# A change to a kernel

A Trainium2 kernel in raw Bass for eight cores. Each change is traced through the code before it is run; then its result is given, and at the end why.

## The inputs

From the reference program:

~~~python
D_MODEL = 1024
BATCH = 8
SEQ = 2048
DEPTH = 4
DEC_BATCH = 128
DEC_SEQ = 8
PAST_LEN = 16384
PAGE_SIZE = 128
POOL_WINDOWS = (2, 4, 8, 16)
N_POOL_GROUPS = len(POOL_WINDOWS)
POOL_GROUP_DIM = D_MODEL // 8
WIDTH_A = N_POOL_GROUPS * POOL_GROUP_DIM
POOL_BUF = max(POOL_WINDOWS) - 1
CHUNK = 128
N_SGU_HEADS = 8
SGU_HEAD_DIM = D_MODEL // N_SGU_HEADS
WIDTH_B = N_SGU_HEADS * SGU_HEAD_DIM
D_FF = 4 * D_MODEL
D_IN = WIDTH_A + 2 * WIDTH_B + 2 * D_MODEL
EPS = 1e-6
kernel_name = "pool_sgu_gated_hybrid_step"
def setup_inputs(seed: int = 0) -> dict:
    key = jax.random.key(seed)
    ks = jax.random.split(key, 24)
    f32 = jnp.float32
    def nrm(k, shape, scale):
        return jax.random.normal(k, shape, f32) * scale
    return {
        "x_prompt": nrm(ks[0], (BATCH, SEQ, D_MODEL), 1.0),
        "x_sample": nrm(ks[1], (DEC_BATCH, DEC_SEQ, D_MODEL), 1.0),
        "state_pool": nrm(ks[2], (DEPTH, DEC_BATCH, POOL_BUF, WIDTH_A), 1.0),
        "w_in": nrm(ks[3], (DEPTH, D_MODEL, D_IN), D_MODEL ** -0.5),
        "w_pool_grp": nrm(ks[4], (DEPTH, N_POOL_GROUPS, POOL_GROUP_DIM, POOL_GROUP_DIM), POOL_GROUP_DIM ** -0.5),
        "pool_scale": 1.0 + nrm(ks[5], (DEPTH, WIDTH_A), 0.1),
        "w_spatial": nrm(ks[6], (DEPTH, N_SGU_HEADS, CHUNK, CHUNK), 0.1),
        "b_spatial": 1.0 + nrm(ks[7], (DEPTH, N_SGU_HEADS, CHUNK), 0.1),
        "ln_v_g": 1.0 + nrm(ks[8], (DEPTH, WIDTH_B), 0.05),
        "ln_v_b": nrm(ks[9], (DEPTH, WIDTH_B), 0.02),
        "w_branch_a": nrm(ks[10], (DEPTH, WIDTH_A, D_MODEL), WIDTH_A ** -0.5),
        "w_branch_b": nrm(ks[11], (DEPTH, WIDTH_B, D_MODEL), WIDTH_B ** -0.5),
        "w_out": nrm(ks[12], (DEPTH, D_MODEL, D_MODEL), D_MODEL ** -0.5),
        "w_up": nrm(ks[13], (DEPTH, D_MODEL, D_FF), D_MODEL ** -0.5),
        "w_down": nrm(ks[14], (DEPTH, D_FF, D_MODEL), D_FF ** -0.5),
        "g_pre_mix": 1.0 + nrm(ks[15], (DEPTH, D_MODEL), 0.05),
        "g_post_mix": 1.0 + nrm(ks[16], (DEPTH, D_MODEL), 0.05),
        "g_pre_ffn": 1.0 + nrm(ks[17], (DEPTH, D_MODEL), 0.05),
        "g_post_ffn": 1.0 + nrm(ks[18], (DEPTH, D_MODEL), 0.05),
    }
~~~

## The kernel

This version passes the check below. Parts that the changes do not touch are left out, as marked.

~~~python
import numpy as np
from collections import deque
from contextlib import ExitStack
import concourse.bass as bass
import concourse.mybir as mybir
from concourse.bass_utils import run_bass_kernel_spmd
F32 = mybir.dt.float32
BF16 = mybir.dt.bfloat16
I32 = mybir.dt.int32
AF = mybir.ActivationFunctionType
ALU = mybir.AluOpType
D = 1024
DIN = 4608
DFF = 4096
DEPTH = 4
NCORES = 8
SEQ = 2048
EPS = 1e-6
TMAX = 768
NTOK = SEQ + 128
BLOCKS = [(0, 768, False), (768, 768, False), (1536, 512, True)]
C_A, C_U, C_V, C_GA, C_GB = 0, 512, 1536, 2560, 3584
NSLOT = 4
SLOT_ELEMS = 4096
# ... lines 25 to 31 stand in the diff
class Sched:
    def __init__(self, nc, es):
        self.nc = nc
        self.es = es
        self.eng = {"pe": nc.tensor, "act": nc.scalar, "dve": nc.vector, "pool": nc.gpsimd, "sp": nc.sync}
        self.sems = {}
        self.val = {}
        self.seen = {e: {} for e in self.eng}
        self.lw = {}
# ... lines 41 to 52 left out
    def op(self, eng, reads, writes, emit, semkey=None, inc=1, extra=()):
        e = self.eng[eng]
        own = semkey if semkey is not None else eng
        deps = {}
        def add(d):
            if d is None:
                return
            k, v = d
            if k == eng and (eng == "pe" or not SAME_ENGINE_SYNC):
                return
            if deps.get(k, 0) < v:
                deps[k] = v
# ... lines 65 to 79 left out
        inst.then_inc(self.sems[own], inc)
        tick = (own, self.val[own])
# ... lines 82 to 89 left out
    def dma(self, reads, writes, out, in_):
        i = self.ring
        self.ring = (self.ring + 1) % NRING
        key = ("d", i)
        prev = (key, self.val[key])
        return self.op("sp", reads, writes, lambda e: e.dma_start(out=out, in_=in_), semkey=key, inc=16,
                       extra=(prev,) if prev[1] > 0 else ())
# ... lines 97 to 102 left out
def build():
    nc = bass.Bass("TRN2", target_bir_lowering=False)
    def din(name, shape):
        return nc.dram_tensor(name, shape, F32, kind="ExternalInput").ap()
    def dout(name, shape):
        return nc.dram_tensor(name, shape, F32, kind="ExternalOutput").ap()
# ... lines 109 to 116 left out
    ln_g = din("ln_g", [DEPTH, 1024])
    ln_b = din("ln_b", [DEPTH, 1024])
# ... lines 119 to 133 left out
    svs = dout("svs", [DEPTH, 128, D])
    es = ExitStack()
    with es:
        S = Sched(nc, es)
        def sb(name, shape, dt):
            return es.enter_context(nc.sbuf_tensor(name, shape, dt))
        hT = sb("hT", [128, 8, NTOK], BF16)
        R = sb("R", [128, 32 * TMAX], BF16)
        oT = sb("oT", [128, 6, 1024], F32)
        xin = [sb(f"xin{i}", [128, 1024], F32) for i in range(NX)]
        htok = [sb(f"htok{i}", [128, 1024], BF16) for i in range(2)]
        sqj = [sb(f"sqj{i}", [128, 1024], BF16) for i in range(2)]
        grow = [sb(f"grow{i}", [128, 1024], F32) for i in range(2)]
# ... lines 147 to 151 left out
        B3 = R[:, O_B3:O_B3 + 8 * TMAX].rearrange("p (i f) -> p i f", f=1024)
# ... lines 153 to 165 left out
        Cs = sb("Cs", [128, 8, 128], F32)
        bb16 = sb("bb16", [128, 1024], BF16)
        ident = sb("ident", [128, 128], F32)
        ident16 = sb("ident16", [128, 128], BF16)
        trilT = sb("trilT", [128, 128], F32)
        bmask = sb("bmask", [128, 128], F32)
        rep16 = sb("rep16", [128, 128], BF16)
        invcnt = sb("invcnt", [128, 4, 15], F32)
        atail = sb("atail", [128, 4, 15], F32)
# ... lines 175 to 181 stand in the diff
        nry = sb("nry", [128, 8], F32)
        nrt = sb("nrt", [128, 8], F32)
        ms = sb("ms", [128, 18], F32)
        vstats = sb("vstats", [128, 6, 2, 6], F32)
        vmv = sb("vmv", [128, 6, 2], F32)
        vrs = sb("vrs", [128, 8], F32)
        vnm = sb("vnm", [128, 8], F32)
        ps = [es.enter_context(nc.psum_tensor(f"ps{i}", [128, 512], F32)) for i in range(8)]
        st = {"rot": 0, "aux": 0, "sg": 0, "x": 0, "slot": 0, "alt": 0, "sqj": 0, "htok": 0}
        def nxt(name, n):
            v = st[name]
            st[name] = (v + 1) % n
            return v
# ... lines 195 to 201 left out
        def copy_op(eng, reads, writes, out, in_):
            if eng == "act":
                return S.op("act", reads, writes, lambda e: e.activation(out=out, in_=in_, func=AF.Copy))
            return S.op("dve", reads, writes, lambda e: e.tensor_copy(out=out, in_=in_))
# ... lines 206 to 211 left out
        def b3row(i, f0=0, n=1024):
            return span(O_B3 + i * 1024 + f0, O_B3 + i * 1024 + f0 + n)
        def aek(g, lo, hi):
            return span(O_AE + 2 * (g * AW + lo), O_AE + 2 * (g * AW + hi))
        def hk(t0, n):
            return [("hT", t) for t in range(t0 // 128, (t0 + n) // 128)]
        xfree = deque(range(NX))
        def xslot():
            v = xfree.popleft()
            return v, xin[v], ("xin", v)
        def xdone(slot):
# ... lines 223 to 232 stand in the diff
                for f in bgq.popleft():
                    f()
        def drain_bg():
            while bgq:
                for f in bgq.popleft():
                    f()
        class Steps:
            def __init__(self):
                self.at = {}
            def add(self, step, f):
                self.at.setdefault(step, []).append(f)
            def flush(self):
                if self.at:
                    bgq.extend(self.at.get(q, []) for q in range(max(self.at) + 1))
# ... lines 247 to 259 stand in the diff
        def release(slab):
            sfree.append(slab[0])
            pump()
# ... lines 263 to 268 left out
        def x_src(tile):
            return xs if tile == 16 else xp[128 * tile:128 * (tile + 1), :]
        def x_dst(tile):
            return ys if tile == 16 else yp[128 * tile:128 * (tile + 1), :]
        def proj_group(kc, lhs_fn, rhs_fn, reads, N, b=None, start=True, stop=True):
# ... lines 274 to 279 left out
                                    stop=(stop and k == kc - 1))
                return last
            S.op("pe", reads, [("ps", b)], emit)
# ... lines 283 to 288 stand in the diff
                 lambda e: e.activation(out=sqj[q][:, :], in_=oT[:, i, :], func=AF.Square, accum_out=dst))
        def newton(n, akeys, emit_a, dst, dkey):
            S.op("dve", akeys, ["nra"], emit_a)
# ... lines 292 to 304 left out
        def rsqrt(n, corr):
            keys = [("ssq", i) for i in range(n)]
            if corr:
                newton(n, keys + ["epsq"],
                       lambda e: e.scalar_tensor_tensor(out=nra[:, 0:n], in0=ssq[:, 0:n], scalar=1.0 / 1024.0,
                                                        in1=epsq[:, 0:n], op0=ALU.mult, op1=ALU.add), rr[:, 0:n], "rr")
            else:
                newton(n, keys,
                       lambda e: e.tensor_scalar(out=nra[:, 0:n], in0=ssq[:, 0:n], scalar1=1.0 / 1024.0, scalar2=EPS,
                                                 op0=ALU.mult, op1=ALU.add), rr[:, 0:n], "rr")
        def eps_term(tiles):
            n, t0 = len(tiles), tiles[0]
            S.op("dve", [("ms", t) for t in tiles], ["epsq"],
                 lambda e: e.tensor_scalar(out=epsq[:, 0:n], in0=ms[:, t0:t0 + n], scalar1=1.0 / 1024.0, scalar2=EPS,
                                           op0=ALU.mult, op1=ALU.add))
            S.op("dve", ["epsq"], ["epsq"],
                 lambda e: e.scalar_tensor_tensor(out=epsq[:, 0:n], in0=epsq[:, 0:n], scalar=EPS, in1=epsq[:, 0:n],
                                                  op0=ALU.mult, op1=ALU.mult))
        def make_h(i, norm, qh):
            okeys = [("oT", i, 0), ("oT", i, 1)]
            if norm:
                S.op("dve", okeys + ["rr", ("grow", 1)], [("htok", qh)],
                     lambda e: e.scalar_tensor_tensor(out=htok[qh][:, :], in0=oT[:, i, :], scalar=rr[:, i:i + 1],
                                                      in1=grow[1][:], op0=ALU.mult, op1=ALU.mult))
# ... lines 329 to 335 stand in the diff
                last = None
                for c in range(8):
# ... lines 338 to 345 stand in the diff
                def mk(i=i, q=q):
                    q["q"] = nxt("htok", 2)
                    make_h(i, norm, q["q"])
                P.add(at + pitch * i, mk)
                P.add(at + pitch * i + pitch, lambda tile=tile, q=q: trans_h(tile, q["q"]))
            return at + pitch * (len(tiles) - 1) + 3
        def init_steps(tiles):
            P = Steps()
            n = len(tiles)
            for i, tile in enumerate(tiles):
                P.add(i, lambda i=i, tile=tile: S.dma([], [("oT", i, 0), ("oT", i, 1)], oT[:, i, :], x_src(tile)))
                P.add(i + 5, lambda i=i: square_acc(i, ssq[:, i:i + 1], ("ssq", i)))
# ... lines 358 to 384 stand in the diff
                if kind == 0:
# ... lines 386 to 426 stand in the diff
            def ld_wsp():
                sl["wsp"] = xslot()
                S.dma([], [sl["wsp"][2]], sl["wsp"][1][:].rearrange("p (h s) -> p h s", h=8), w_sp[l].rearrange("h t s -> t h s"))
                sl["bsb"] = xslot()
                S.dma([], [sl["bsb"][2]], sl["bsb"][1][:], b_sp[l:l + 1, :].broadcast_to([128, 1024]))
                sl["bb"] = xslot()
                S.dma([], [sl["bb"][2]], sl["bb"][1][:], ln_b[l:l + 1, :].broadcast_to([128, 1024]))
                sl["wpg"] = xslot()
# ... lines 435 to 468 left out
            def cc(h0, samp):
# ... lines 470 to 483 left out
                else:
                    for hh in range(4):
                        S.op("dve", [("ps", b), sl["bsb"][2]], [("Cs", h0)],
                             lambda e, hh=hh: e.tensor_tensor(
# ... lines 488 to 498 left out
            P.add(10, lambda: cc(4, False))
            P.add(11, lambda: cc(0, True))
            P.add(12, lambda: cc(4, True))
# ... lines 502 to 515 stand in the diff
                _, stg_t, stk = stg_slot
                stg = stg_t[:, :].rearrange("p (a f) -> p a f", a=2)
                for hh in range(2):
                    S.dma([], [stk], stg[0:120, hh, :], sp_in[l, hh * 120:(hh + 1) * 120, :])
            def v_group(slab, half, i):
                slh, svh = slab
                issamp = samp and i == NT - 1
                b = proj_group(8, lambda k: hT[:, k, H + i * 128:H + (i + 1) * 128], lambda k: svh[:, k, :],
# ... lines 524 to 541 left out
            def samp_state():
                for hh in range(2):
# ... lines 544 to 551 left out
                    for g in range(4):
                        lo = SBASE + hh * 8 * 23
                        dst = aext[:, g, lo:lo + 8 * 23].rearrange("p (q r) -> p q r", r=23)[:, :, 0:15]
# ... lines 555 to 559 left out
            def a_stage(slab, n, n0, N):
                sl_a, sv_a = slab
                for j in range(4):
# ... lines 563 to 565 left out
                    if pe_ > n0:
                        S.op("act", [("ps", b)], aek(j, LD + n0, LD + pe_),
                             lambda e, b=b, j=j, pe_=pe_: e.activation(out=aext[:, j, LD + n0:LD + pe_],
                                                                      in_=ps[b][:, 0:pe_ - n0], func=AF.Copy))
                    if samp and n0 + N > npr:
                        o0 = npr - n0
                        dst = aext[:, j, SBASE:SBASE + 368].rearrange("p (q r) -> p q r", r=23)[:, :, 15:23]
                        S.op("act", [("ps", b)], aek(j, SBASE, SBASE + 368),
                             lambda e, b=b, dst=dst, o0=o0: e.activation(
                                 out=dst, in_=ps[b][:, o0:o0 + 128].rearrange("p (q r) -> p q r", r=8), func=AF.Copy))
# ... lines 576 to 582 stand in the diff
                         lambda e: e.activation(out=atail[:, :, :], in_=aext[:, :, npr + LD - 15:npr + LD], func=AF.Copy))
                if samp:
                    b = aux()
# ... lines 586 to 608 left out
            def pool_chain(g, seg, ta, tb, tk, t3x, t3k):
                kind, c0, L, n = seg
# ... lines 611 to 672 left out
            def u_group(slab, h, n, n0, N):
                sl, sv = slab
                hh = h % 4
                b = proj_group(8, lambda k: sv[:, k, hh * 128:(hh + 1) * 128], lambda k: hT[:, k, H + n0:H + n0 + N],
                               [("wslot", sl)] + hk(H + n0, N), N)
                S.op("act", [("ps", b)], chunk(O_B0, h, n0, N),
                     lambda e: e.activation(out=B0[:, h, n0:n0 + N], in_=ps[b][:, 0:N], func=AF.Gelu_apprx_tanh))
            def v_finish():
                for i in range(NT):
                    S.op("dve", [("vstats", i, 0), ("vstats", i, 1)], [("vmv", i)],
                         lambda e: e.bn_aggr(out=vmv[:, i, :], in_=vstats[:, i, :, :].rearrange("p a s -> p (a s)")))
                newton(NT, [("vmv", i) for i in range(NT)],
                       lambda e: e.tensor_scalar(out=nra[:, 0:NT], in0=vmv[:, 0:NT, 1], scalar1=EPS, scalar2=None, op0=ALU.add),
                       vrs[:, 0:NT], "vrs")
# ... lines 687 to 717 stand in the diff
                pe_ = min(n0 + N, npr)
                if pe_ > n0:
                    pq.extend(pooling(("p", n0, pe_ - n0, n)))
            if samp:
                samp_state()
                pq.extend(pooling(("s", 0, 8, 1)))
            def pool_ops(k):
                for _ in range(k):
                    if pq:
                        pq.popleft()()
            for half in range(2):
# ... lines 729 to 738 stand in the diff
            def wpg_stage(n, n0, N):
                for g in (3, 2, 1, 0):
                    ck = chunk(O_DT, g, n0, N)
                    b = proj_group(1, lambda k: wpg[:, g, :], lambda k: dT[:, g, n0:n0 + N], ["wpg"] + ck, N)
                    S.op("act", [("ps", b), "pcB"], ck,
                         lambda e, b=b, g=g: e.activation(out=dT[:, g, n0:n0 + N], in_=ps[b][:, 0:N], func=AF.Copy,
                                                          scale=pscol(l, g)))
            if l == 0 and bi == 0:
# ... lines 747 to 762 stand in the diff
                h4 = (h // 4) * 4
                def emit(e):
                    last = None
                    for ti, i in enumerate(tiles):
                        Wt = WsT if (samp and i == NT - 1) else WmT
                        last = e.matmul(ps[b][:, ti * 128:(ti + 1) * 128], lhsT=B3[:, i, h * 128:(h + 1) * 128],
                                        rhs=Wt[:, h, :], start=True, stop=True)
                    return last
                S.op("pe", [k for i in tiles for k in b3row(i, h * 128, 128)] + [("WmT", h4), ("WsT", h4)], [("ps", b)], emit)
                npt = len(tiles) - (1 if (samp and tiles[-1] == NT - 1) else 0)
                if npt > 0:
                    S.op("dve", [("ps", b), ("Cm", h4), "pcB"], [("ps", b)],
                         lambda e: e.scalar_tensor_tensor(
                             out=ps[b][:, 0:npt * 128].rearrange("p (a t) -> p a t", a=npt),
                             in0=ps[b][:, 0:npt * 128].rearrange("p (a t) -> p a t", a=npt),
                             scalar=lngcol(l, h), in1=Cm[:, h, :].unsqueeze(1).broadcast_to([128, npt, 128]),
                             op0=ALU.mult, op1=ALU.add))
                if npt < len(tiles):
                    S.op("dve", [("ps", b), ("Cs", h4), "pcB"], [("ps", b)],
                         lambda e: e.scalar_tensor_tensor(
                             out=ps[b][:, npt * 128:(npt + 1) * 128], in0=ps[b][:, npt * 128:(npt + 1) * 128],
                             scalar=lngcol(l, h), in1=Cs[:, h, :], op0=ALU.mult, op1=ALU.add))
                ck = chunk(O_B0, h, n0, N)
# ... lines 786 to 791 stand in the diff
            def gate(idx, key):
                j, n = jn[idx]
                n0, N = subs[n]
                jj = j % 4
                if idx % 8 == 0:
                    gsl[key] = take()
                sl, sv = gsl[key]
                b = proj_group(8, lambda k: sv[:, k, jj * 128:(jj + 1) * 128], lambda k: hT[:, k, H + n0:H + n0 + N],
# ... lines 800 to 819 left out
            def branch_b(idx):
# ... lines 821 to 826 left out
                q = sgq["b", idx]
                b = proj_group(8, lambda k: sv[:, k, jj * 128:(jj + 1) * 128], lambda k: B0[:, k, n0:n0 + N],
                               [("wslot", sl)] + chunks(O_B0, range(8), n0, N), N)
                S.op("dve", [("ps", b), ("sg", q)], [("ps", b)],
                     lambda e: e.tensor_tensor(out=ps[b][:, 0:N], in0=ps[b][:, 0:N], in1=sgring[q][:, 0:N], op=ALU.mult))
                ck = chunk(O_AE, j, n0, N)
                S.op("dve", [("ps", b)] + ck, ck,
# ... lines 834 to 854 stand in the diff
                sl, sv = slab
# ... lines 856 to 863 stand in the diff
            T = npr + (128 if samp else 0)
            NT = T // 128
            subs = [(0, 384), (384, T - 384)]
# ... lines 867 to 873 stand in the diff
                for jj in range(4):
                    j = s8 * 4 + jj
                    for n, (n0, N) in enumerate(subs):
                        b = proj_group(8, lambda k: sv[:, k, jj * 128:(jj + 1) * 128], lambda k: hT[:, k, H + n0:H + n0 + N],
                                       [("wslot", sl)] + hk(H + n0, N), N)
                        ck = chunk(0, j, n0, N)
                        S.op("act", [("ps", b)], ck,
                             lambda e: e.activation(out=fT[:, j, n0:n0 + N], in_=ps[b][:, 0:N], func=AF.Relu))
# ... lines 882 to 905 stand in the diff
                S.op("act", [("fs", i)], [("fs", i)],
                     lambda e: e.activation(out=rr[:, i:i + 1], in_=rr[:, i:i + 1], func=AF.Ln))
                S.op("act", [("fs", i)], [("fs", i), "rr"],
                     lambda e: e.activation(out=rr[:, i:i + 1], in_=rr[:, i:i + 1], func=AF.Exp, scale=-0.5))
            for half in range(2):
                banks = [bank() for _ in range(NT)]
# ... lines 912 to 937 stand in the diff
                for c0 in (C_A, C_V, C_V + 512, C_U, C_U + 512, C_GA):
                    slab_list.append((wview(w_in_l, c0, 512), 8, 512))
                slab_list.append((wview(w_ba[l], 0, 1024), 4, 1024))
                slab_list.append((wview(w_in_l, C_GA + 512, 512), 8, 512))
                for half in range(2):
                    slab_list.append((wview(w_in_l, C_GB + 512 * half, 512), 8, 512))
                    slab_list.append((wview(w_bb[l], 512 * half, 512), 8, 512))
                for half in range(2):
                    slab_list.append((wview(w_out[l], 512 * half, 512), 8, 512))
            for bi in range(3):
                for s8 in range(8):
                    slab_list.append((wview(w_up[l], 512 * s8, 512), 8, 512))
# ... lines 950 to 971 stand in the diff
        rp_slot = xslot()
        _, rp, rpk = rp_slot
        S.dma([], [rpk], rp[:, 0:128], c_rep)
        S.op("dve", [rpk], ["rep16"], lambda e: e.tensor_copy(out=rep16[:], in_=rp[:, 0:128]))
        xdone(rp_slot)
        pst_slot = xslot()
        _, pst, pstk = pst_slot
        S.dma([], [pstk], pst[0:32, 0:128], ln_g.rearrange("l (c p) -> (l c) p", p=128))
        S.dma([], [pstk], pst[32:48, 0:128], pool_scale.rearrange("l (c p) -> (l c) p", p=128))
        prep_done = {"v": False}
        def pcb():
# ... lines 983 to 986 left out
            xdone(pst_slot)
        def mark():
            prep_done["v"] = True
        bgq.append([pcb])
        prep_steps(0)
        bgq.append([mark])
        init_steps(blk_tiles[1])
# ... lines 994 to 1009 stand in the diff
_CONSTS = None
def _consts():
    global _CONSTS
    if _CONSTS is None:
# ... lines 1014 to 1027 left out
def kernel(x_prompt, x_sample, state_pool, w_in, w_pool_grp, pool_scale, w_spatial, b_spatial,
# ... lines 1029 to 1054 left out
    svs = np.concatenate([r[c]["svs"].reshape(DEPTH, 16, 8, D) for c in range(NCORES)], axis=1)
    return (y_prompt.astype(np.float32), y_sample.astype(np.float32), spp.astype(np.float32),
            sps.astype(np.float32), svs.astype(np.float32))
~~~

## The check

Each version is built for the chip and then run in the instruction-level simulator with its race detector on. The run must end, and the outputs must be finite and agree with the reference within bounds. A version can fail by a data race, a semaphore race, a deadlock, NaN or inf, wrong values, a read of memory that it has not written, or a refusal by the build. The simulator fills memory that was never written with NaN and refuses most reads of bytes that still belong to an earlier tile. The race detector takes semaphore waits and drains, with what follows from them, as order. Queue order serves between TensorE's matmuls and transposes, except in the row-tile case below; on another engine it does not order a compute instruction's write after an earlier compute instruction's read, whatever the distance. It also counts as data races, when nothing orders them, two engines on one PSUM bank and 32-partition quadrant, reads included; two matmuls from different row tiles of one tiling mode into one bank and quadrant; and two Pool instructions in which different Q7 cores both read or both write the same 16 partitions, the cores being counted from each operand's start partition. A wait on an engine's compute instruction covers its earlier compute instructions. Most reads of SBUF or PSUM bytes last written under another tensor's name are refused, padding included.

## Change 1, to the kernel above

~~~diff
--- before.py
+++ after.py
@@ -25,7 +25,7 @@
 ROT_BANKS = [0, 1, 2, 3, 4, 5]
 AUX_BANKS = [6, 7]
 NRING = 10
-NX = 5
+NX = 6
 GRAN = 32
 NSG = 5
 SAME_ENGINE_SYNC = True
@@ -175,7 +175,7 @@
         t3 = sb("t3", [128, 16], F32)
         t3p = sb("t3p", [128, 16], F32)
         ssq = sb("ssq", [128, 8], F32)
-        ssq2 = sb("ssq2", [128, 8], F32)
+        ssh = [sb(f"ssh{i}", [128, 8], F32) for i in range(2)]
         rr = sb("rr", [128, 8], F32)
         epsq = sb("epsq", [128, 8], F32)
         nra = sb("nra", [128, 8], F32)
@@ -223,10 +223,10 @@
             xfree.append(slot[0])
         bgq = deque()
         pace = {"rate": 0.0, "acc": 0.0}
-        def set_pace(groups):
-            pace["rate"] = len(bgq) / groups
+        def set_pace(total):
+            pace["rate"] = len(bgq) / total
             pace["acc"] = 0.0
-        def tick(weight=1.0):
+        def tick(weight):
             pace["acc"] += pace["rate"] * weight
             while bgq and pace["acc"] >= 1.0:
                 pace["acc"] -= 1.0
@@ -247,13 +247,14 @@
         slab_list = deque()
         sfree = deque(range(NSLOT))
         sready = deque()
-        def pump():
-            while sfree and slab_list:
+        def pump(limit=NSLOT, extra=()):
+            while sfree and slab_list and limit > 0:
+                limit -= 1
                 src_ap, kc, ncols = slab_list.popleft()
                 s = sfree.popleft()
                 dst = wslot[s][:, 0:kc * ncols].rearrange("p (k n) -> p k n", k=kc)
                 S.op("pool", [], [("wslot", s)], lambda e, dst=dst, src_ap=src_ap: e.dma_start(out=dst, in_=src_ap),
-                     semkey=("w", s), inc=16)
+                     semkey=("w", s), inc=16, extra=extra)
                 sready.append((s, dst))
         def take():
             return sready.popleft()
@@ -283,6 +284,17 @@
             return b
         def load_rows(which, kind, l):
             S.dma([], [("grow", which)], grow[which][:], g_all[kind][l:l + 1, :].broadcast_to([128, 1024]))
+        def evict_out(b, i, half):
+            q = nxt("sqj", 2)
+            S.op("act", [("ps", b)], [("sqj", q), ("ssh", half, i)],
+                 lambda e: e.activation(out=sqj[q][:, 0:512], in_=ps[b][:, 0:512], func=AF.Square,
+                                        accum_out=ssh[half][:, i:i + 1]))
+            S.op("dve", [("ps", b), ("grow", 0)], [("oT", i, half)],
+                 lambda e: e.tensor_tensor(out=oT[:, i, half * 512:(half + 1) * 512], in0=ps[b][:, 0:512],
+                                           in1=grow[0][:, half * 512:(half + 1) * 512], op=ALU.mult))
+        def sum_halves(n):
+            S.op("dve", [("ssh", h, i) for h in range(2) for i in range(n)], [("ssq", i) for i in range(n)],
+                 lambda e: e.tensor_tensor(out=ssq[:, 0:n], in0=ssh[0][:, 0:n], in1=ssh[1][:, 0:n], op=ALU.add))
         def square_acc(i, dst, dkey):
             q = nxt("sqj", 2)
             S.op("act", [("oT", i, 0), ("oT", i, 1)], [("sqj", q), dkey],
@@ -329,7 +341,7 @@
             else:
                 S.op("dve", okeys + [("grow", 1)], [("htok", qh)],
                      lambda e: e.tensor_tensor(out=htok[qh][:, :], in0=oT[:, i, :], in1=grow[1][:], op=ALU.mult))
-        def trans_h(tile, qh):
+        def trans_h(tile, qh, eng="act"):
             b = aux()
             pv = ps[b][:, :].bitcast(BF16).rearrange("p (c t) -> p c t", c=8)
             def emit(e):
@@ -338,8 +350,7 @@
                     last = e.transpose(out=pv[:, c, :], in_=htok[qh][:, c * 128:(c + 1) * 128], identity=ident16[:])
                 return last
             S.op("pe", [("htok", qh), "ident16"], [("ps", b)], emit)
-            S.op("act", [("ps", b)], [("hT", tile)],
-                 lambda e: e.activation(out=hT[:, :, tile * 128:(tile + 1) * 128], in_=pv, func=AF.Copy))
+            copy_op(eng, [("ps", b)], [("hT", tile)], hT[:, :, tile * 128:(tile + 1) * 128], pv)
         def h_steps(P, at, tiles, norm, pitch):
             for i, tile in enumerate(tiles):
                 q = {}
@@ -358,27 +369,21 @@
             P.add(n + 7, lambda: rsqrt(n, False))
             h_steps(P, n + 8, tiles, True, 1)
             P.flush()
-        def post1(i):
-            S.op("dve", [("oT", i, 0), ("oT", i, 1), "rr", ("grow", 0)], [("oT", i, 0), ("oT", i, 1)],
+        def post(i, tile, slot):
+            S.op("dve", [("oT", i, 0), ("oT", i, 1), "rr", slot[2]], [("oT", i, 0), ("oT", i, 1)],
                  lambda e: e.scalar_tensor_tensor(out=oT[:, i, :], in0=oT[:, i, :], scalar=rr[:, i:i + 1],
-                                                  in1=grow[0][:], op0=ALU.mult, op1=ALU.mult))
-        def post2(i, tile, slot):
-            S.op("dve", [("oT", i, 0), ("oT", i, 1), slot[2]], [("oT", i, 0), ("oT", i, 1)],
-                 lambda e: e.tensor_tensor(out=oT[:, i, :], in0=oT[:, i, :], in1=slot[1][:], op=ALU.add))
+                                                  in1=slot[1][:], op0=ALU.mult, op1=ALU.add))
             S.dma([("oT", i, 0), ("oT", i, 1)], [("xd", tile)], x_dst(tile), oT[:, i, :])
             xdone(slot)
         def xload(tile, first_x):
             slot = xslot()
             S.dma([] if first_x else [("xd", tile)], [slot[2]], slot[1][:], x_src(tile) if first_x else x_dst(tile))
             return slot
-        def boundary_steps(l, kind, tiles):
+        def boundary_steps(l, kind, tiles, more):
             n = len(tiles)
             P = Steps()
             slots = {}
             first_x = l == 0 and kind == 0
-            def rows():
-                load_rows(0, 1 if kind == 0 else 3, l)
-                load_rows(1, 2 if kind == 0 else 0, l if kind == 0 else l + 1)
             def ld(i):
                 slots[i] = xload(tiles[i], first_x)
             def stat(i):
@@ -386,41 +391,29 @@
                     square_acc(i, ms[:, tiles[i]:tiles[i] + 1], ("ms", tiles[i]))
                 else:
                     square_acc(i, ssq[:, i:i + 1], ("ssq", i))
-            P.add(0, rows)
+            def start():
+                sum_halves(n)
+                rsqrt(n, kind == 1)
+            ld(0)
+            ld(1)
+            if more:
+                P.add(0, lambda: load_rows(1, 2 if kind == 0 else 0, l if kind == 0 else l + 1))
             if kind == 1:
                 P.add(0, lambda: eps_term(tiles))
+            P.add(1, start)
+            p = 4
             for i in range(n):
-                P.add(i, lambda i=i: square_acc(i, ssq[:, i:i + 1], ("ssq", i)))
-            P.add(n + 1, lambda: rsqrt(n, kind == 1))
-            p = n + 2
-            for i in range(n):
-                P.add(p - 3 + 2 * i, lambda i=i: ld(i))
-                P.add(p + 2 * i, lambda i=i: post1(i))
-                P.add(p + 3 + 2 * i, lambda i=i: post2(i, tiles[i], slots[i]))
-                P.add(p + 6 + 2 * i, lambda i=i: stat(i))
-            if kind == 0:
-                h_steps(P, p + 5, tiles, False, 2)
-            else:
-                e = p + 6 + 2 * (n - 1)
+                if i >= 2:
+                    P.add(p - 6 + 2 * i, lambda i=i: ld(i))
+                P.add(p + 2 * i, lambda i=i: post(i, tiles[i], slots[i]))
+                if more:
+                    P.add(p + 3 + 2 * i, lambda i=i: stat(i))
+            if more and kind == 0:
+                h_steps(P, p + 1, tiles, False, 2)
+            elif more:
+                e = p + 3 + 2 * (n - 1)
                 P.add(e + 2, lambda: rsqrt(n, False))
-                h_steps(P, e + 3, tiles, True, 1)
-            P.flush()
-        def last_steps(l, tiles):
-            n = len(tiles)
-            P = Steps()
-            slots = {}
-            def ld(i):
-                slots[i] = xload(tiles[i], False)
-            P.add(0, lambda: load_rows(0, 3, l))
-            P.add(0, lambda: eps_term(tiles))
-            for i in range(n):
-                P.add(i, lambda i=i: square_acc(i, ssq[:, i:i + 1], ("ssq", i)))
-            P.add(n + 1, lambda: rsqrt(n, True))
-            p = n + 2
-            for i in range(n):
-                P.add(p - 3 + 2 * i, lambda i=i: ld(i))
-                P.add(p + 2 * i, lambda i=i: post1(i))
-                P.add(p + 3 + 2 * i, lambda i=i: post2(i, tiles[i], slots[i]))
+                h_steps(P, e + 4, tiles, True, 2)
             P.flush()
         def prep_steps(l):
             sl = {}
@@ -502,14 +495,16 @@
             P.add(12, release_stage)
             P.flush()
         blk_tiles = [list(range(0, 6)), list(range(6, 12)), list(range(12, 17))]
-        def mix_phase(l, bi):
+        def mix_phase(l, bi, between=None):
             p0, npr, samp = BLOCKS[bi]
             T = npr + (128 if samp else 0)
             NT = T // 128
             subs = [(0, 384), (384, T - 384)]
             SBASE = LD + npr
             H = p0
-            set_pace(80)
+            W_A, W_V, W_U, W_GA, W_GB = 1.3, 0.15, 0.15, 1.4, 1.6
+            set_pace(8 * W_A + 2 * NT * W_V + 16 * W_U + 16 * W_GA + 15 * W_GB)
+            load_rows(0, 1, l)
             vs = xslot() if samp else None
             if samp:
                 stg_slot = xslot()
@@ -576,7 +571,7 @@
                         S.op("act", [("ps", b)], [anw[2]],
                              lambda e, b=b, j=j, o0=o0: e.activation(out=anw[1][:, j * 128:(j + 1) * 128], in_=ps[b][:, o0:o0 + 128],
                                                                      func=AF.Copy))
-                    tick()
+                    tick(W_A)
             def a_outputs():
                 if bi < len(BLOCKS) - 1:
                     S.op("act", [k for g in range(4) for k in aek(g, npr + LD - 15, npr + LD)], ["atail"],
@@ -687,31 +682,38 @@
                 S.op("dve", ["vrs"] + [("vmv", i) for i in range(NT)], ["vnm"],
                      lambda e: e.scalar_tensor_tensor(out=vnm[:, 0:NT], in0=vmv[:, 0:NT, 0], scalar=-1.0, in1=vrs[:, 0:NT],
                                                       op0=ALU.mult, op1=ALU.mult))
-                for i in range(NT):
-                    issamp = samp and i == NT - 1
-                    if issamp:
-                        S.op("act", [vs[2], "vrs", "vnm"], b3row(i),
-                             lambda e: e.activation(out=B3[:, i, :], in_=vs[1][:, :], func=AF.Identity,
-                                                    scale=vrs[:, i:i + 1], bias=vnm[:, i:i + 1]))
-                        S.op("act", [vs[2], "vrs", "vnm"], [vs[2]],
-                             lambda e: e.activation(out=vs[1][:, :], in_=vs[1][:, :], func=AF.Identity,
-                                                    scale=vrs[:, i:i + 1], bias=vnm[:, i:i + 1]))
-                        for (src, op) in ((ln_g, ALU.mult), (ln_b, ALU.add)):
-                            row = xslot()
-                            _, rt, rk = row
-                            S.dma([], [rk], rt[:], src[l:l + 1, :].broadcast_to([128, 1024]))
-                            S.op("dve", [vs[2], rk], [vs[2]],
-                                 lambda e, rt=rt, op=op: e.tensor_tensor(out=vs[1][:, :], in0=vs[1][:, :], in1=rt[:], op=op))
-                            xdone(row)
-                        S.dma([vs[2]], [("svs", l)], svs[l], vs[1][:, :])
-                        xdone(vs)
-                    else:
-                        S.op("dve", b3row(i) + ["vrs", "vnm"], b3row(i),
-                             lambda e: e.tensor_scalar(out=B3[:, i, :], in0=B3[:, i, :], scalar1=vrs[:, i:i + 1],
-                                                       scalar2=vnm[:, i:i + 1], op0=ALU.mult, op1=ALU.add))
+                for i in range(NT - 1 if samp else NT):
+                    S.op("dve", b3row(i) + ["vrs", "vnm"], b3row(i),
+                         lambda e: e.tensor_scalar(out=B3[:, i, :], in0=B3[:, i, :], scalar1=vrs[:, i:i + 1],
+                                                   scalar2=vnm[:, i:i + 1], op0=ALU.mult, op1=ALU.add))
+            def samp_v():
+                i = NT - 1
+                S.op("act", [vs[2], "vrs", "vnm"], b3row(i),
+                     lambda e: e.activation(out=B3[:, i, :], in_=vs[1][:, :], func=AF.Identity,
+                                            scale=vrs[:, i:i + 1], bias=vnm[:, i:i + 1]))
+            def samp_out():
+                i = NT - 1
+                S.op("act", [vs[2], "vrs", "vnm"], [vs[2]],
+                     lambda e: e.activation(out=vs[1][:, :], in_=vs[1][:, :], func=AF.Identity,
+                                            scale=vrs[:, i:i + 1], bias=vnm[:, i:i + 1]))
+                rows = []
+                for src in (ln_g, ln_b):
+                    row = xslot()
+                    S.dma([], [row[2]], row[1][:], src[l:l + 1, :].broadcast_to([128, 1024]))
+                    rows.append(row)
+                return rows
+            def samp_out2(rows):
+                for row, op in zip(rows, (ALU.mult, ALU.add)):
+                    S.op("dve", [vs[2], row[2]], [vs[2]],
+                         lambda e, row=row, op=op: e.tensor_tensor(out=vs[1][:, :], in0=vs[1][:, :], in1=row[1][:], op=op))
+                    xdone(row)
+                S.dma([vs[2]], [("svs", l)], svs[l], vs[1][:, :])
+                xdone(vs)
             slab = take()
             for n, (n0, N) in enumerate(subs):
                 a_stage(slab, n, n0, N)
+                if n == 0 and between is not None:
+                    between()
             release(slab)
             pq = deque()
             for n, (n0, N) in enumerate(subs):
@@ -729,10 +731,10 @@
                 slab = take()
                 for i in range(NT):
                     v_group(slab, half, i)
-                    pool_ops(3)
+                    pool_ops(3 if samp else 2)
                     if half == 0 and i == 2:
                         a_outputs()
-                    tick()
+                    tick(W_V)
                 release(slab)
             pool_ops(len(pq))
             v_finish()
@@ -747,16 +749,6 @@
                 while not prep_done["v"]:
                     for f in bgq.popleft():
                         f()
-            for half in range(2):
-                slab = take()
-                for hh in range(4):
-                    h = half * 4 + hh
-                    for n, (n0, N) in enumerate(subs):
-                        u_group(slab, h, n, n0, N)
-                        tick()
-                    if h >= 6:
-                        wpg_stage(h - 6, subs[h - 6][0], subs[h - 6][1])
-                release(slab)
             def spatial(h, n, n0, N):
                 tiles = list(range(n0 // 128, (n0 + N) // 128))
                 b = bank()
@@ -786,6 +778,21 @@
                 S.op("dve", [("ps", b)] + ck, ck,
                      lambda e: e.tensor_tensor(out=B0[:, h, n0:n0 + N], in0=B0[:, h, n0:n0 + N],
                                                in1=ps[b][:, 0:N], op=ALU.mult))
+            SLAG = 6
+            for idx in range(16):
+                h, n = idx // 2, idx % 2
+                if idx % 8 == 0:
+                    slab = take()
+                u_group(slab, h, n, *subs[n])
+                tick(W_U)
+                if idx % 8 == 7:
+                    release(slab)
+                if samp and idx == SLAG - 1:
+                    samp_v()
+                if idx in (9, 11):
+                    wpg_stage((idx - 9) // 2, *subs[(idx - 9) // 2])
+                if idx >= SLAG:
+                    spatial((idx - SLAG) // 2, (idx - SLAG) % 2, *subs[(idx - SLAG) % 2])
             jn = [(j, n) for j in range(8) for n in range(2)]
             sgq = {}
             gsl = {}
@@ -834,21 +841,26 @@
                      lambda e: e.tensor_tensor(out=B2[:, j, n0:n0 + N], in0=B2[:, j, n0:n0 + N], in1=ps[b][:, 0:N], op=ALU.add))
                 if idx % 8 == 7:
                     release(gsl["bb"])
-            for idx in range(19):
+            rows = None
+            for idx in range(18):
                 if idx < 16:
                     gate(idx, "a")
-                if idx >= 2 and idx - 2 < 16:
+                if idx < SLAG:
+                    q = 16 - SLAG + idx
+                    spatial(q // 2, q % 2, *subs[q % 2])
+                if idx >= 2:
                     branch_a(idx - 2)
-                    tick()
-                if idx >= 3:
-                    spatial(jn[idx - 3][0], jn[idx - 3][1], *subs[jn[idx - 3][1]])
+                    tick(W_GA)
+                if samp and idx == 9:
+                    rows = samp_out()
+                if samp and idx == 14:
+                    samp_out2(rows)
             for idx in range(18):
                 if idx < 16:
                     gate(idx, "b")
-                    tick()
                 if idx >= 2:
                     branch_b(idx - 2)
-                    tick()
+                    tick(W_GB)
             drain_bg()
             for half in range(2):
                 slab = take()
@@ -856,8 +868,7 @@
                 for i in range(NT):
                     b = proj_group(8, lambda k: B2[:, k, i * 128:(i + 1) * 128], lambda k: sv[:, k, :],
                                    [("wslot", sl)] + chunks(O_AE, range(8), i * 128, 128), 512)
-                    S.op("act", [("ps", b)], [("oT", i, half)],
-                         lambda e: e.activation(out=oT[:, i, half * 512:(half + 1) * 512], in_=ps[b][:, 0:512], func=AF.Copy))
+                    evict_out(b, i, half)
                 release(slab)
         def ffn_phase(l, bi):
             p0, npr, samp = BLOCKS[bi]
@@ -867,7 +878,8 @@
             H = p0
             final = l == DEPTH - 1 and bi == 2
             tiles = blk_tiles[bi]
-            set_pace(58)
+            load_rows(0, 3, l)
+            set_pace(64 + 3 * NT * 1.35 - 3)
             for s8 in range(8):
                 slab = take()
                 sl, sv = slab
@@ -882,24 +894,12 @@
                         S.op("dve", ck, ck,
                              lambda e: e.tensor_tensor(out=fT[:, j, n0:n0 + N], in0=fT[:, j, n0:n0 + N],
                                                        in1=fT[:, j, n0:n0 + N], op=ALU.mult))
-                        tick()
+                        tick(1.0)
                 release(slab)
-            drain_bg()
             xs_slots = {}
-            if final:
-                load_rows(0, 3, l)
-                eps_term(tiles)
-                for i in range(NT):
-                    xs_slots[i] = xload(tiles[i], False)
-            def half_stat(i, half):
-                q = nxt("sqj", 2)
-                dst, dkey = (ssq, "ssq") if half == 0 else (ssq2, "ssq2")
-                S.op("act", [("oT", i, half)], [("sqj", q), (dkey, i)],
-                     lambda e: e.activation(out=sqj[q][:, 0:512], in_=oT[:, i, half * 512:(half + 1) * 512],
-                                            func=AF.Square, accum_out=dst[:, i:i + 1]))
             def finish_scale(i):
-                S.op("dve", [("ssq", i), ("ssq2", i)], [("fs", i)],
-                     lambda e: e.tensor_tensor(out=ssq[:, i:i + 1], in0=ssq[:, i:i + 1], in1=ssq2[:, i:i + 1], op=ALU.add))
+                S.op("dve", [("ssh", 0, i), ("ssh", 1, i)], [("fs", i)],
+                     lambda e: e.tensor_tensor(out=ssq[:, i:i + 1], in0=ssh[0][:, i:i + 1], in1=ssh[1][:, i:i + 1], op=ALU.add))
                 S.op("dve", [("fs", i), "epsq"], [("fs", i)],
                      lambda e: e.scalar_tensor_tensor(out=rr[:, i:i + 1], in0=ssq[:, i:i + 1], scalar=1.0 / 1024.0,
                                                       in1=epsq[:, i:i + 1], op0=ALU.mult, op1=ALU.add))
@@ -912,26 +912,27 @@
                 for ks in range(4):
                     slab = take()
                     sl, sv = slab
+                    if half == 0 and ks == 3:
+                        drain_bg()
+                        if final:
+                            eps_term(tiles)
+                            for i in range(NT):
+                                xs_slots[i] = xload(tiles[i], False)
                     for i in range(NT):
                         proj_group(8, lambda k: fT[:, ks * 8 + k, i * 128:(i + 1) * 128], lambda k: sv[:, k, :],
                                    [("wslot", sl)] + chunks(0, range(ks * 8, ks * 8 + 8), i * 128, 128), 512,
                                    b=banks[i], start=(ks == 0), stop=(ks == 3))
+                        if half == 0 and ks < 3:
+                            tick(1.35)
                         if ks == 3:
-                            b = banks[i]
-                            S.op("act", [("ps", b)], [("oT", i, half)],
-                                 lambda e: e.activation(out=oT[:, i, half * 512:(half + 1) * 512], in_=ps[b][:, 0:512],
-                                                        func=AF.Copy))
-                            if final:
-                                half_stat(i, half)
-                                if half == 1:
-                                    finish_scale(i)
-                                    if i > 0:
-                                        post1(i - 1)
-                                        post2(i - 1, tiles[i - 1], xs_slots[i - 1])
+                            evict_out(banks[i], i, half)
+                            if final and half == 1:
+                                finish_scale(i)
+                                if i > 0:
+                                    post(i - 1, tiles[i - 1], xs_slots[i - 1])
                     release(slab)
             if final:
-                post1(NT - 1)
-                post2(NT - 1, tiles[NT - 1], xs_slots[NT - 1])
+                post(NT - 1, tiles[NT - 1], xs_slots[NT - 1])
         for l in range(DEPTH):
             w_in_l = w_in[l]
             for bi in range(3):
@@ -950,22 +951,34 @@
                 for half in range(2):
                     for ks in range(4):
                         slab_list.append((wview(w_down[l, 1024 * ks:1024 * (ks + 1), :], 512 * half, 512), 8, 512))
-        pump()
+        S.dma([], [("oT", 0, 0), ("oT", 0, 1)], oT[:, 0, :], x_src(0))
         S.dma([], ["ident"], ident[:], c_ident)
-        for i in range(2):
+        load_rows(1, 0, 0)
+        for i in range(1, 6):
             S.dma([], [("oT", i, 0), ("oT", i, 1)], oT[:, i, :], x_src(i))
-        load_rows(1, 0, 0)
-        for i in range(2, 6):
-            S.dma([], [("oT", i, 0), ("oT", i, 1)], oT[:, i, :], x_src(i))
+        pump(1, (S.lw[("oT", 0, 0)],))
+        pump(NSLOT, (S.lw[("oT", 5, 0)],))
         S.op("dve", ["ident"], ["ident16"], lambda e: e.tensor_copy(out=ident16[:], in_=ident[:]))
+        def first_scale(i):
+            square_acc(i, ssq[:, i:i + 1], ("ssq", i))
+            S.op("act", [("ssq", i)], [("fs", i)], lambda e: e.activation(out=rr[:, i:i + 1], in_=ssq[:, i:i + 1], func=AF.Ln,
+                                                                         bias=EPS, scale=1.0 / 1024.0))
+            S.op("act", [("fs", i)], [("fs", i), "rr"],
+                 lambda e: e.activation(out=rr[:, i:i + 1], in_=rr[:, i:i + 1], func=AF.Exp, scale=-0.5))
+        def first_h(i):
+            q = nxt("htok", 2)
+            okeys = [("oT", i, 0), ("oT", i, 1)]
+            S.op("dve", okeys + [("fs", i), ("grow", 1)], [("htok", q)],
+                 lambda e: e.scalar_tensor_tensor(out=htok[q][:, :], in0=oT[:, i, :], scalar=rr[:, i:i + 1],
+                                                  in1=grow[1][:], op0=ALU.mult, op1=ALU.mult))
+            trans_h(i, q, "dve")
         for i in range(6):
-            square_acc(i, ssq[:, i:i + 1], ("ssq", i))
-            S.op("act", [("ssq", i)], ["rr"], lambda e, i=i: e.activation(out=rr[:, i:i + 1], in_=ssq[:, i:i + 1], func=AF.Ln,
-                                                                         bias=EPS, scale=1.0 / 1024.0))
-            S.op("act", ["rr"], ["rr"], lambda e, i=i: e.activation(out=rr[:, i:i + 1], in_=rr[:, i:i + 1], func=AF.Exp, scale=-0.5))
-            q = nxt("htok", 2)
-            make_h(i, True, q)
-            trans_h(i, q)
+            first_scale(i)
+        for i in range(3):
+            first_h(i)
+        def second_part():
+            for i in range(3, 6):
+                first_h(i)
         S.dma([], ["trilT"], trilT[:], c_tril)
         S.dma([], ["bmask"], bmask[:], c_bmask)
         S.dma([], ["invcnt"], invcnt[:].rearrange("p g w -> p (g w)"), c_invcnt)
@@ -994,16 +1007,14 @@
         init_steps(blk_tiles[2])
         for l in range(DEPTH):
             for bi in range(3):
-                mix_phase(l, bi)
-                boundary_steps(l, 0, blk_tiles[bi])
+                mix_phase(l, bi, second_part if l == 0 and bi == 0 else None)
+                boundary_steps(l, 0, blk_tiles[bi], True)
             for bi in range(3):
                 if bi == 2 and l + 1 < DEPTH:
                     prep_steps(l + 1)
                 ffn_phase(l, bi)
-                if not (bi == 2 and l == DEPTH - 1) and not l == DEPTH - 1:
-                    boundary_steps(l, 1, blk_tiles[bi])
-                elif bi < 2:
-                    last_steps(l, blk_tiles[bi])
+                if l < DEPTH - 1 or bi < 2:
+                    boundary_steps(l, 1, blk_tiles[bi], l < DEPTH - 1)
         drain_bg()
         S.finish()
     return nc
~~~

### Trace

1. The hunks in order.
- `NX` 5 to 6: one more `xin` slot, [128,1024] fp32.
- `ssq2` becomes `ssh[0..1]`.
- `set_pace`/`tick` take weights.
- `pump` gains `limit` and `extra` (sems `("w", s)`).
- New `evict_out` (ACT Square from `ps[b]`, DVE multiply from `ps[b]` into `oT`) and `sum_halves`.
- `trans_h` gains an engine.
- `post1`/`post2` merge into `post`; `boundary_steps` absorbs `last_steps`; `ld(0)`, `ld(1)` run at once.
- `mix_phase`: `between`, weights, `load_rows(0, 1, l)` at the start.
- `v_finish` splits into `samp_v`, `samp_out`, `samp_out2`.
- `u_group` loop interleaves `spatial` with lag 6; `wpg_stage` at idx 9, 11.
- Gate loops reordered; output projection uses `evict_out`.
- `ffn_phase`: `load_rows(0, 3, l)` at the start, `drain_bg` moved to half 0, ks 3; `evict_out`; `finish_scale` reads `ssh`.
- Prologue: DMA order, two `pump` calls, `first_scale`, `first_h`, `second_part`.

2. `evict_out`, first call: `mix_phase(0, 0)`, half 0, i = 0. `proj_group` records a PE write of `("ps", b)`. The ACT op has reads `[("ps", b)]`, writes `[("sqj", q), ("ssh", 0, 0)]`, and reads `ps[b][:, 0:512]` on all 128 partitions. The DVE op has reads `[("ps", b), ("grow", 0)]`, writes `[("oT", 0, 0)]`, and reads the same `ps[b][:, 0:512]`. Both wait on the PE tick. Does the DVE op wait for the ACT op?

3. The two ops share one key, `("ps", b)`, and both list it among reads only. The DVE op's written key `("oT", i, half)` is not touched by the Square; the Square's written keys `sqj` and `ssh` are not read by the DVE op. No declared write-read, read-write or write-write edge joins them. The lines of `Sched.op` that build `deps` (65 to 79) and record accesses (82 to 89) are left out. The printed `add` skips only same-engine PE edges; `self.lw` names a last-writer table. The printed PSUM-touching DVE ops that need exclusive use put `("ps", b)` in writes only where they really write the bank (`spatial`, `branch_b`). Each printed earlier PSUM consumer in the passing code is a single engine per bank use, or a chain with declared writes; the old eviction was one ACT Copy, and `half_stat` read `oT` in SBUF.

4. Could a transitive order exist? For i = 0 the DVE op depends on PE, on the `grow[0]` DMA and on earlier readers of `oT[0]` (drained background ops). None of these follow the Square just issued. For i = 1 the DVE op on bank b+1 again has no wait on the ACT tick. The Trainium skill, page "PSUM — Partial Sum Buffer", states that a ScalarE read and a VectorE read on one bank and quadrant collide, reads against reads included, and that the guard must be a semaphore per bank and quadrant. The check counts the same pair as a data race. Both instructions are released by the same PE increment and cover the same four quadrants. On the printed keys this is an unordered pair, met at the first output projection of layer 0, block 0, and repeated in every `evict_out`.

5. Prologue, earlier in time. `pump(1, (S.lw[("oT", 0, 0)],))` passes the tick of the first DMA as `extra`; `dma` passes `extra=(prev,)` with `prev = (key, val)`, and `tick = (own, self.val[own])` has that shape. The store into `lw` is left out. Slot 0 is issued first, then slots 1 to 3 since `sfree` empties.

6. `first_scale(i)` writes `rr[:, i]` under `("fs", i)` and `"rr"`. `first_h(i)` reads `rr[:, i]` under `("fs", i)`, so it waits on Exp i. It does not register as a reader of `"rr"`. Question: can a later writer of `rr` pass it? `init_steps(blk_tiles[1])` queues `rsqrt(n, False)`, which writes `rr[:, 0:6]` on DVE under `"rr"`. `first_h(3..5)` are emitted in `between()`, after `a_stage` n = 0 with four `tick(1.3)` calls. Background queue: `pcb`, 13 prep steps, `mark`, then two init blocks of about 20 steps each, near 55 to 60 entries over a total of 10.4+1.8+2.4+22.4+24 = 61; four ticks pop about 5 entries, all prep. The `oT` DMAs of `init_steps` come later and carry the keys `("oT", i, *)`, which `first_h` reads. The later `newton` reads `ssq` from `square_acc`, which reads `oT[i]` after a DMA that waited on `first_h(i)`; a wait on `first_h(5)` covers earlier DVE ops. The write to `rr` is therefore ordered through that chain. `ssq[:, i]` read by Ln is keyed `("ssq", i)`, and closed.

7. `a_stage` n = 0 reads `hk(0, 384)`, tiles 0 to 2, written by `first_h(0..2)`; n = 1 reads tiles 3 to 5 after `second_part`. `trans_h(i, q, "dve")` reads the bf16 view of an aux bank from DVE alone, a legal read.

8. `load_rows(0, …)` at phase start overwrites `grow[0]`. Its readers are now only the `evict_out` DVE ops of the previous phase, keyed `("grow", 0)`, since `post` no longer uses it. The multiply order changes to (o·g)·r + x, with the squares taken from PSUM before the gain, which matches the old arithmetic.

9. Boundary in the background against the next phase's `evict_out`: mix calls `drain_bg()` before the projection; ffn drains at half 0, ks 3, before the first `evict_out`. `sum_halves` is step 1, well before. In `boundary_steps` with n = 6: `ld(2)` at step 2, `post(0)` at 4, `ld(3)` at 4 (appended after `post(0)`), `ld(5)` at 8, `post(5)` at 14; up to four slots are held. For kind 0, `make_h(0)` at step 5 follows `post(0)`. For kind 1, `stat(i)` writes `ssq` after `rsqrt` read it, keyed; second `rsqrt` at e+2 = 19 follows `post(5)`.

10. Slot count with `NX = 6`, sample block: `ld(0)`, `ld(1)` of block 1, then `vs`, `stg_slot`, and an `anw` slot whose allocation is left out; that is five. Four ticks before `a_outputs` pop steps up to 2 or more, adding `ld(2)` as the sixth before `post(0)` frees one. The count is tight; the release points of `stg_slot` and `anw` are left out, so an empty `xfree` at build time is possible but not shown. The extra 4 KiB of SBUF cannot be summed with lines 147 to 165 missing.

11. Spatial order: `spatial(q)` at idx q+6 follows `u_group` q. In the sample block `samp_v` at idx 5 writes `B3` row 4 before `spatial(0, 1)` at idx 7. The last six run at gate idx 0 to 5. `branch_a(0)` at idx 2 follows both `wpg_stage` calls. In `finish_scale`, `ssq[:, i]` is written under `("fs", i)` after the drain, with DVE waits reaching back through `evict_out`.

12. Weighing. A build failure from slots or space is possible but rests on unseen lines. The ACT Square and DVE multiply in `evict_out` read one PSUM bank with no joining key on every schedule, unless the hidden part of `Sched.op` serialises PSUM readers, which the printed lines do not show. The forecast is a data race at the first output projection.

Verdict before the run: it fails with a data race (chance of passing: 36 in 100).

### Result

The version failed with a data race.

~~~text
PsumBankConflict: PSUM bank conflict (core 0): DVE READ(ps4) and the earlier Activation READ(ps4) both use PSUM bank 4, partitions 0-31, and nothing orders them: the earlier instruction is Activation instruction #118 and engine DVE is only synchronized with Activation instructions through #117.
Prior Instruction I-2050 : ACT Activation out=[dt.bfloat16@sqj1_set:[[1024, 128], [1, 512]], dt.float32@ssh0_set:[[8, 128], [1, 1]]] in=[dt.float32@ps4_set:[[512, 128], [1, 512]], 0, 1, 0] func=ActivationFunctionType.Square  update:S[s_act]++1
Current Instruction I-2052 : DVE TensorTensor out=[dt.float32@oT_set:[[6144, 128], [1, 512]]] in=[dt.float32@ps4_set:[[512, 128], [1, 512]], dt.float32@grow0_set:[[1024, 128], [1, 512]]] op=AluOpType.mult  update:S[s_dve]++1
~~~

## Trying a fix

Steps 2 to 4 found this fault: I-2050 is the Square of `evict_out`, I-2052 its multiply, both reading `ps4`, with DVE synchronized only through Activation #117. The multiply must wait for #118; reading `("ssh", half, i)`, which the Square writes, supplies that. No other printed bank use pairs these engines unkeyed.

~~~diff
--- before.py
+++ after.py
@@ -290,5 +290,5 @@
                  lambda e: e.activation(out=sqj[q][:, 0:512], in_=ps[b][:, 0:512], func=AF.Square,
                                         accum_out=ssh[half][:, i:i + 1]))
-            S.op("dve", [("ps", b), ("grow", 0)], [("oT", i, half)],
+            S.op("dve", [("ps", b), ("grow", 0), ("ssh", half, i)], [("oT", i, half)],
                  lambda e: e.tensor_tensor(out=oT[:, i, half * 512:(half + 1) * 512], in0=ps[b][:, 0:512],
                                            in1=grow[0][:, half * 512:(half + 1) * 512], op=ALU.mult))
~~~

The multiply now waits for the Square's own tick, in all mix and ffn evictions, and the bank's next matmul still waits for both readers. No space or slot is added; the simulator was reached, so the build had already allocated every slot. The remaining risk is a later fault hidden so far: `ffn_phase` now runs background steps while its banks accumulate, and the PSUM banks of left-out prep lines are not shown. Chance of passing: 83 in 100.

The patched version passed the check.

The pass confirms the cause: one added read key orders each multiply after its Square. The patch cures the fault, giving up only the overlap of the two PSUM reads, which the rule forbids. That the bank's next matmul "still waits for both readers" rests on left-out lines of `Sched.op`, a guess that the pass supports. The patched version was not run on a chip.

## Why change 1 failed

The rule that decides is that two engines must not use one PSUM bank and quadrant at once, even for two reads. It comes from the check and from the Trainium skill, page "PSUM — Partial Sum Buffer". Before the change each bank that `evict_out` now empties was evicted by one ACT Copy, and the statistics read SBUF, so no second engine met it there. A chip could be harmed too: the page reports a collision error and wrong read data for a ScalarE read against a VectorE read (not run here).

The trace in hindsight. Steps 2 to 4 decided it, and they hold. Two counts are off. Step 9's "up to four slots" should be three, since `post(0)` frees a slot before `ld(3)` takes one. Step 10's "Four ticks before `a_outputs`" is wrong: `tick(W_A)` runs in the `j` loop for both `subs`, so eight such calls come first. With 18 entries over a total of 60.7 they pop three, steps 0 to 2, where four calls would pop one; the sixth slot that the step predicts still follows. Step 3 and the verdict rested on the left-out dependency lines of `Sched.op`; the message settles that they do not serialize readers. Step 10 rested on left-out slot releases and an unsummed SBUF total; the build succeeded, so neither `xfree` nor space ran out. Step 6's queue length was an estimate. The failing run stopped early, but the patched version, which differs in one read key of `evict_out`, ran the same prologue and passed.

To carry over. When a change makes two engines, such as an ACT Square and a DVE multiply, use the same PSUM bank and 32-partition quadrant, check that something orders them, such as a semaphore wait, directly or through a chain. In this scheduler two reads of one key give no edge; where nothing else orders the pair, one of them can declare the bank as written, or the later one can read a key that the earlier one writes.
